# A change to a kernel

A Trainium2 kernel in Tile. Each change is traced through the code before it is run; then its result is given, and at the end why.

## The inputs

From the reference program:

~~~python
D_MODEL = 2048
BATCH = 1
SEQ = 512
DEPTH = 1
PLE_DIM = 256
ATTN_WIDTH = D_MODEL // 2
CONV_WIDTH = D_MODEL - ATTN_WIDTH
HEAD_DIM = 64
N_Q_HEADS = ATTN_WIDTH // HEAD_DIM
N_KV_HEADS = 4
GQA_GROUP = N_Q_HEADS // N_KV_HEADS
KV_WIDTH = N_KV_HEADS * HEAD_DIM
WINDOW = 128
BLOCK = 128
ROT_DIM = HEAD_DIM // 4
ROPE_THETA = 500000.0
CONV_K = 3
CONV_GROUPS = 16
EPS = 1e-6
NEG_INF = -1e30
SEG_WIDTHS = (ATTN_WIDTH, KV_WIDTH, KV_WIDTH, ATTN_WIDTH,
              CONV_WIDTH, CONV_WIDTH, CONV_WIDTH, CONV_WIDTH)
IN_WIDTH = sum(SEG_WIDTHS)
SPLITS = [int(v) for v in np.cumsum(SEG_WIDTHS)[:-1]]
kernel_name = "hymba_swa_sink_shortconv_ple"
_drawn_inputs = setup_inputs
def setup_inputs(seed: int = 0) -> dict:
    key = jax.random.key(seed)
    ks = jax.random.split(key, 16)
    f32 = jnp.float32
    nrm = lambda k, shape, scale: jax.random.normal(k, shape, f32) * scale
    return {
        "x": nrm(ks[0], (BATCH, SEQ, D_MODEL), 1.0),
        "p": nrm(ks[1], (DEPTH, BATCH, SEQ, PLE_DIM), 1.0),
        "norm_gain": 1.0 + nrm(ks[2], (DEPTH, D_MODEL), 0.02),
        "w_in": nrm(ks[3], (DEPTH, D_MODEL, IN_WIDTH), D_MODEL ** -0.5),
        "q_norm_gain": 1.0 + nrm(ks[4], (DEPTH, HEAD_DIM), 0.02),
        "k_norm_gain": 1.0 + nrm(ks[5], (DEPTH, HEAD_DIM), 0.02),
        "attn_sinks": nrm(ks[6], (DEPTH, N_Q_HEADS), 0.5),
        "conv_w": nrm(ks[7], (DEPTH, CONV_K, CONV_WIDTH), CONV_K ** -0.5),
        "w_out": nrm(ks[8], (DEPTH, D_MODEL, D_MODEL), D_MODEL ** -0.5),
        "ple_gate_norm_gain": 1.0 + nrm(ks[9], (DEPTH, D_MODEL), 0.02),
        "w_ple_gate": nrm(ks[10], (DEPTH, D_MODEL, D_MODEL), D_MODEL ** -0.5),
        "b_ple_gate": nrm(ks[11], (DEPTH, D_MODEL), 0.01),
        "w_ple_proj": nrm(ks[12], (DEPTH, PLE_DIM, D_MODEL), PLE_DIM ** -0.5),
        "ple_norm_gain": 1.0 + nrm(ks[13], (DEPTH, D_MODEL), 0.02),
    }
def setup_inputs(seed=0):
    import zlib
    import numpy as np
    out = dict(_drawn_inputs(seed))
    spreads = {}
    factors = {'norm_gain': 3.79,
     'q_norm_gain': 180.33,
     'k_norm_gain': 154.707,
     'attn_sinks': 200.0,
     'ple_gate_norm_gain': 200.0,
     'b_ple_gate': 200.0,
     'ple_norm_gain': 200.0}
    for name, (base, spread) in spreads.items():
        noise = np.random.default_rng([zlib.crc32(name.encode()), seed]).standard_normal(out[name].shape)
        drawn = base * np.exp(spread * noise) if base else spread * noise
        out[name] = __import__('jax').numpy.asarray(drawn.astype(out[name].dtype))
    for name, factor in factors.items():
        out[name] = (out[name] * factor).astype(out[name].dtype)
    return out
~~~

## The kernel

This version passes the check below.

~~~python
from contextlib import ExitStack
import numpy as np
import concourse.bass as bass
import concourse.tile as tile
from concourse import mybir
from concourse._compat import with_exitstack
F32 = mybir.dt.float32
F32R = mybir.dt.float32r
AF = mybir.ActivationFunctionType
ALU = mybir.AluOpType
P = 128
T = 512
D = 2048
KT = D // P
NB = T // P
HD = 64
NH = 16
NKV = 4
ROT = 16
EPS = 1e-6
NEG = -1e30
TQ, TK, TV, TGA, TCB, TCC, TCH, TGC = 0, 8, 10, 12, 20, 28, 36, 44
NIN = 52
def f32(ap):
    return ap.bitcast(F32)
@with_exitstack
def hymba_layer(ctx: ExitStack, tc: tile.TileContext, io):
    nc = tc.nc
    PSUM = bass.MemoryType.PSUM
    ctx.enter_context(tc.manual_schedule(engines={mybir.EngineType.PE}))
    const = ctx.enter_context(tc.tile_pool(name="const", bufs=1))
    big = ctx.enter_context(tc.tile_pool(name="big", bufs=64))
    wraw = ctx.enter_context(tc.tile_pool(name="wraw", bufs=3))
    wsp = ctx.enter_context(tc.tile_pool(name="wsp", bufs=2))
    ps_g = ctx.enter_context(tc.tile_pool(name="ps_g", bufs=2, space=PSUM))
    ps_s = ctx.enter_context(tc.tile_pool(name="ps_s", bufs=1, space=PSUM))
    ps_t = ctx.enter_context(tc.tile_pool(name="ps_t", bufs=2, space=PSUM))
    ps_o = ctx.enter_context(tc.tile_pool(name="ps_o", bufs=1, space=PSUM))
    ps_m = ctx.enter_context(tc.tile_pool(name="ps_m", bufs=1, space=PSUM))
    rowp = ctx.enter_context(tc.tile_pool(name="rowp", bufs=3))
    small = ctx.enter_context(tc.tile_pool(name="small", bufs=4))
    dram = ctx.enter_context(tc.tile_pool(name="dram", bufs=1, space=bass.MemoryType.DRAM))
    def cload(name, shape):
        t = const.tile(shape, F32, name=name)
        nc.gpsimd.dma_start(t, io[name])
        return t
    order = [TQ + i for i in range(8)]
    for i in range(8):
        order += [TCC + i, TCH + i, TCB + i]
    order += [TGA + i for i in range(8)] + [TGC + i for i in range(8)]
    jobs = [io["w_kv"][i] for i in range(8)]
    jobs += [io["w_in"][t, hf] for t in order for hf in range(2)]
    jobs += [io["w_out"][t, hf] for t in range(KT) for hf in range(2)]
    jobs += [io["w_ple_proj"][i] for i in range(4)]
    jobs += [io["w_ple_gate"][t, hf] for t in range(KT) for hf in range(2)]
    raws, splits = {}, {}
    RAW_AHEAD, SPLIT_AHEAD = 2, 1
    def want(i):
        for j in range(min(i + RAW_AHEAD + 1, len(jobs))):
            if j not in raws:
                raws[j] = wraw.tile([P, 8, P], F32, name="raw")
                nc.sync.dma_start(raws[j], jobs[j])
        for j in range(min(i + SPLIT_AHEAD + 1, len(jobs))):
            if j not in splits:
                wh = wsp.tile([P, 8, P], F32R, name="wh")
                wl = wsp.tile([P, 8, P], F32R, name="wl")
                nc.scalar.copy(wh, raws[j])
                nc.vector.tensor_tensor(wl, raws[j], f32(wh), op=ALU.subtract)
                splits[j] = (wh, wl)
        return splits[i]
    def split_tile(src, scale=None, name="s"):
        h = big.tile([P, T], F32R, tag="big", name=name + "h")
        l = big.tile([P, T], F32R, tag="big", name=name + "l")
        if scale is None:
            nc.scalar.copy(h, src)
            nc.vector.tensor_tensor(l, src, f32(h), op=ALU.subtract)
        else:
            nc.scalar.activation(h, src, AF.Copy, scale=scale)
            nc.vector.scalar_tensor_tensor(l, src, scale, f32(h), op0=ALU.mult, op1=ALU.subtract)
        return h, l
    later = []
    clock = [0]
    def at(when, fn):
        later.append((when, len(later), fn))
    def tick():
        clock[0] += 1
        for item in sorted(x for x in later if x[0] <= clock[0]):
            later.remove(item)
            item[2]()
    def flush():
        while later:
            tick()
    def mm3(ps, wh, wl, ah, al, first, last):
        nc.tensor.matmul(ps, wh, ah, start=first, stop=False)
        nc.tensor.matmul(ps, wh, al, start=False, stop=False)
        nc.tensor.matmul(ps, wl, ah, start=False, stop=last)
    job = [0]
    def next_job():
        job[0] += 1
        return want(job[0] - 1)
    def gemm_tile(acts):
        ps = ps_g.tile([P, T], F32, name="psg")
        for hf in range(2):
            wh, wl = next_job()
            for kk in range(8):
                k = hf * 8 + kk
                mm3(ps, wh[:, kk, :], wl[:, kk, :], *acts[k], k == 0, k == KT - 1)
                if kk % 2:
                    tick()
        return ps
    norm_g = const.tile([P, KT], F32, name="norm_gain")
    nc.scalar.dma_start(norm_g, io["norm_gain"])
    start = ExitStack()
    stage = start.enter_context(tc.tile_pool(name="stage", bufs=2))
    xt = []
    for k in range(KT):
        x_k = stage.tile([P, T], F32, name="x", bufs=6)
        nc.scalar.dma_start(x_k, io["x"][k])
        xt.append(x_k)
    ident = cload("ident", [P, P])
    gate_g = cload("ple_gate_norm_gain", [P, KT])
    gate_b = cload("b_ple_gate", [P, KT])
    ple_g = cload("ple_norm_gain", [P, KT])
    ind = cload("ind", [P, 2])
    qg, kg = cload("q_norm_gain", [P, 2]), cload("k_norm_gain", [P, 2])
    sink = cload("attn_sinks", [P, NH])
    convw = cload("conv_w", [P, 3, 8])
    half_neg = const.tile([P, 16], F32, name="half_neg")
    nc.gpsimd.memset(half_neg, -0.5)
    ones2 = const.tile([P, 2], F32, name="ones2")
    nc.gpsimd.memset(ones2, 1.0)
    nsink = const.tile([P, NH], F32, name="nsink")
    nc.vector.tensor_scalar(nsink, sink, -1.0, None, op0=ALU.mult)
    def rstd(src, n, width, out):
        ms = small.tile([P, 16], F32, name="ms")
        nc.vector.tensor_scalar(ms[:, :width], src, 1.0 / n, EPS, op0=ALU.mult, op1=ALU.add)
        nc.gpsimd.tensor_tensor(out, ms[:, :width], half_neg[:, :width], op=ALU.pow)
    def rstd_rows(acc, n, name):
        pm = ps_m.tile([P, T], F32, name="psm")
        for b in range(NB):
            nc.tensor.matmul(pm[:, 2 * b : 2 * b + 2], acc[:, b * P : (b + 1) * P], ones2, start=True, stop=True)
        r = const.tile([P, NB], F32, name="r_" + name)
        rstd(pm[:, 0 : 2 * NB : 2], n, NB, r)
        rb = big.tile([P, NB, P], F32, tag="big", name="rb")
        nc.vector.tensor_copy(rb, r.unsqueeze(2).broadcast_to([P, NB, P]))
        pb = ps_m.tile([P, T], F32, name="psm")
        for b in range(NB):
            nc.tensor.transpose(pb[:, b * P : (b + 1) * P], rb[:, b, :], ident)
        out = rowp.tile([P, T], F32, tag="rows", name="rows_" + name)
        nc.scalar.copy(out, pb)
        return r, out
    acc = stage.tile([P, T], F32, name="acc_x", bufs=1)
    hs = []
    kv_ps = [pool.tile([P, T], F32, name=nm) for pool, nm in ((ps_g, "psg"), (ps_t, "pst")) for _ in range(2)]
    for k in range(KT):
        if k % 2 == 0:
            wh, wl = next_job()
        hs.append(split_tile(xt[k], norm_g[:, k : k + 1], name="hs"))
        for t in range(4):
            b = (k % 2) * 4 + t
            mm3(kv_ps[t], wh[:, b, :], wl[:, b, :], *hs[k], k == 0, k == KT - 1)
        if k == 0:
            nc.scalar.activation(acc, xt[0], AF.Square)
        else:
            sq = stage.tile([P, T], F32, name="sq_x")
            nc.scalar.activation(sq, xt[k], AF.Square)
            nc.vector.tensor_tensor(acc, acc, sq, op=ALU.add)
    want(job[0])
    rx_tok, rx = rstd_rows(acc, D, "x")
    rx2 = rowp.tile([P, T], F32, tag="rows", name="rows_xx")
    nc.vector.tensor_tensor(rx2, rx, rx, op=ALU.mult)
    rx2_tok = const.tile([P, NB], F32, name="rx2_tok")
    nc.vector.tensor_tensor(rx2_tok, rx_tok, rx_tok, op=ALU.mult)
    start.close()
    mixraw = [None] * 16
    with ExitStack() as att:
        tab = att.enter_context(tc.tile_pool(name="tab", bufs=1))
        ap = att.enter_context(tc.tile_pool(name="ap", bufs=2))
        cw = att.enter_context(tc.tile_pool(name="cw", bufs=2))
        mask = tab.tile([P, 2 * P], F32, name="mask")
        nc.gpsimd.dma_start(mask, io["mask"])
        cos = tab.tile([P, T], F32, name="cos")
        sin = tab.tile([P, T], F32, name="sin")
        nc.gpsimd.dma_start(cos, io["cos"])
        nc.gpsimd.dma_start(sin, io["sin"])
        half = ROT // 2
        shuf = [i + half if i < half else i - half if i < ROT else i for i in range(32)]
        vv = tab.tile([P, NB, NKV, 2, HD], F32R, name="vv")
        nscale = tab.tile([P, NB, NH], F32, name="nscale")
        def squares(ps):
            sq = big.tile([P, T], F32, tag="big", name="sqh")
            nc.scalar.activation(sq, ps, AF.Square)
            return sq
        def head_scale(sq, out):
            pm = ps_m.tile([P, T], F32, name="psm")
            for b in range(NB):
                nc.tensor.matmul(pm[:, 2 * b : 2 * b + 2], sq[:, b * P : (b + 1) * P], ind, start=True, stop=True)
            ms = small.tile([P, NB, 2], F32, name="msh")
            sums = pm[:, : 2 * NB].rearrange("p (b h) -> p b h", h=2)
            nc.vector.tensor_tensor(ms, sums, rx2_tok.unsqueeze(2).broadcast_to([P, NB, 2]), op=ALU.mult)
            nc.vector.tensor_scalar(ms, ms, 1.0 / HD, EPS, op0=ALU.mult, op1=ALU.add)
            nc.gpsimd.tensor_tensor(ms, ms, half_neg[:, : 2 * NB].rearrange("p (b h) -> p b h", h=2), op=ALU.pow)
            nc.vector.tensor_tensor(out, ms, rx_tok.unsqueeze(2).broadcast_to([P, NB, 2]), op=ALU.mult)
        def rotate(ps, g):
            t1 = big.tile([P, T], F32, tag="big", name="rot")
            sh = cw.tile([P, T], F32, tag="cw", name="shf", bufs=4)
            nc.vector.stream_shuffle(sh, ps, shuf)
            nc.vector.scalar_tensor_tensor(t1, ps, g[:, 0:1], cos, op0=ALU.mult, op1=ALU.mult)
            nc.vector.scalar_tensor_tensor(sh, sh, g[:, 1:2], sin, op0=ALU.mult, op1=ALU.mult)
            nc.vector.tensor_tensor(t1, t1, sh, op=ALU.add)
            return t1
        khh, kll = [None] * NKV, [None] * NKV
        for t in range(2):
            ps = kv_ps[t]
            sq = squares(ps)
            kr = rotate(ps, kg)
            r = small.tile([P, NB, 2], F32, name="rk")
            def scale_k(sq=sq, r=r):
                head_scale(sq, r)
            def finish_k(t=t, kr=kr, r=r):
                rb = cw.tile([P, NB, 2, HD], F32, tag="cw", name="rkb", bufs=4)
                nc.vector.tensor_copy(rb, r.unsqueeze(3).broadcast_to([P, NB, 2, HD]))
                pb = ps_m.tile([P, T], F32, name="psm")
                for b in range(NB):
                    nc.tensor.transpose(pb[:, b * P : (b + 1) * P], rb[:, b].rearrange("p h d -> p (h d)"), ident)
                nc.vector.tensor_tensor(kr, kr, pb, op=ALU.mult)
                for hf in range(2):
                    j = 2 * t + hf
                    own, oth = slice(hf * HD, hf * HD + HD), slice((1 - hf) * HD, (1 - hf) * HD + HD)
                    khh[j] = big.tile([P, T], F32R, tag="big", name="khh")
                    kll[j] = big.tile([P, T], F32R, tag="big", name="kll")
                    nc.scalar.copy(khh[j][own], kr[own])
                    nc.scalar.copy(khh[j][oth], kr[own])
                    nc.vector.tensor_tensor(kll[j][own], kr[own], f32(khh[j][own]), op=ALU.subtract)
                    nc.vector.tensor_tensor(kll[j][oth], kr[own], f32(khh[j][own]), op=ALU.subtract)
            at(clock[0] + 1, scale_k)
            at(clock[0] + 6, finish_k)
        for t in range(2):
            vt = big.tile([P, T], F32, tag="big", name="vt")
            nc.vector.tensor_tensor(vt, kv_ps[2 + t], rx, op=ALU.mult)
            def finish_v(t=t, vt=vt):
                pb = ps_m.tile([P, T], F32, name="psm")
                for b in range(NB):
                    nc.tensor.transpose(pb[:, b * P : (b + 1) * P], vt[:, b * P : (b + 1) * P], ident)
                src = pb.rearrange("p (b j d) -> p b j d", b=NB, j=2)
                hi, lo = vv[:, :, 2 * t : 2 * t + 2, 0, :], vv[:, :, 2 * t : 2 * t + 2, 1, :]
                nc.scalar.copy(hi, src)
                nc.vector.tensor_tensor(lo, src, f32(hi), op=ALU.subtract)
            at(clock[0] + 2, finish_v)
        qst = [None] * NH
        def q_tile(t):
            ps = gemm_tile(hs)
            head_scale(squares(ps), nscale[:, :, 2 * t : 2 * t + 2])
            qr = rotate(ps, qg)
            for hf in range(2):
                own, oth = slice(hf * HD, hf * HD + HD), slice((1 - hf) * HD, (1 - hf) * HD + HD)
                st = big.tile([P, T], F32R, tag="big", name="qst")
                nc.scalar.copy(st[own], qr[own])
                nc.vector.tensor_tensor(st[oth], qr[own], f32(st[own]), op=ALU.subtract)
                qst[2 * t + hf] = st
        def q_scale(j):
            sl = nscale[:, :, 4 * j : 4 * j + 4]
            nc.vector.tensor_scalar(sl, sl, -(HD**-0.5), None, op0=ALU.mult)
        def attention(j, n, when):
            lo = 0 if n else P
            kw = 2 * P - lo
            cell = {}
            def scores():
                sc = ps_s.tile([P, 4, 2 * P], F32, name="pss")
                for r in range(4):
                    q = qst[4 * j + r][:, n * P : (n + 1) * P]
                    ks = slice(n * P + lo - P, (n + 1) * P)
                    nc.tensor.matmul(sc[:, r, lo:], q, khh[j][:, ks], start=True, stop=False)
                    nc.tensor.matmul(sc[:, r, lo:], q, kll[j][:, ks], start=False, stop=True)
                t = ap.tile([P, 4, 2 * P], F32, name="prob")
                negm = small.tile([P, 4], F32, name="negm")
                sums = small.tile([P, 4], F32, name="sums")
                sk = small.tile([P, 4], F32, name="sk")
                for r in range(4):
                    h = 4 * j + r
                    nc.vector.tensor_tensor_reduce(
                        t[:, r, lo:], sc[:, r, lo:], mask[:, lo:], nscale[:, n, h : h + 1], nsink[:, h : h + 1],
                        ALU.add, ALU.min, negm[:, r : r + 1],
                    )
                for r in range(4):
                    nc.scalar.activation(
                        t[:, r, lo:], t[:, r, lo:], AF.Exp, scale=-1.0, bias=negm[:, r : r + 1],
                        accum_out=sums[:, r : r + 1],
                    )
                nc.vector.tensor_tensor(sk, sink[:, 4 * j : 4 * j + 4], negm, op=ALU.add)
                nc.scalar.activation(sk, sk, AF.Exp)
                nc.vector.tensor_tensor(sums, sums, sk, op=ALU.add)
                nc.vector.reciprocal(sums, sums)
                for r in range(4):
                    nc.vector.tensor_scalar(t[:, r, lo:], t[:, r, lo:], sums[:, r : r + 1], None, op0=ALU.mult)
                cell["t"] = t
            def turn():
                cell["pt"] = []
                for kt in range(lo // P, 2):
                    pt_ = ps_t.tile([P, T], F32, name="pst")
                    for r in range(4):
                        nc.tensor.transpose(
                            pt_[:, r * P : (r + 1) * P], cell["t"][:, r, kt * P : (kt + 1) * P], ident
                        )
                    h = ap.tile([P, T], F32R, name="pth_a", bufs=2)
                    l = ap.tile([P, T], F32R, name="ptl_a", bufs=2)
                    nc.scalar.copy(h, pt_)
                    nc.vector.tensor_tensor(l, pt_, f32(h), op=ALU.subtract)
                    cell["pt"].append((n - 1 + kt, h, l))
            def values():
                po = ps_o.tile([P, 4, P], F32, name="pso")
                pts = cell["pt"]
                for i, (b, h, l) in enumerate(pts):
                    w = vv[:, b, j].rearrange("p s d -> p (s d)")
                    nc.tensor.matmul(po, w, h, start=i == 0, stop=False)
                    nc.tensor.matmul(po, w, l, start=False, stop=i == len(pts) - 1)
                up = cw.tile([P, 4, P], F32, tag="cw", name="up", bufs=4)
                nc.scalar.copy(up[HD:], po[HD:])
                for r in range(4):
                    m = 2 * j + r // 2
                    if mixraw[m] is None:
                        mixraw[m] = big.tile([P, T], F32, tag="big", name="attn")
                    hf = r % 2
                    nc.vector.tensor_tensor(
                        mixraw[m][hf * HD : (hf + 1) * HD, n * P : (n + 1) * P], po[:HD, r, :], up[HD:, r, :], op=ALU.add
                    )
            at(when, scores)
            at(when + 6, turn)
            at(when + 9, values)
        for t in range(8):
            q_tile(t)
            if t % 2:
                q_scale(t // 2)
        t0 = clock[0] + 4
        for u in range(NKV * NB):
            attention(u // NB, u % NB, t0 + 11 * u)
        for i in range(8):
            ps = gemm_tile(hs)
            zc = cw.tile([P, T], F32, tag="cw", name="zc", bufs=4)
            nc.vector.tensor_tensor(zc, ps, rx2, op=ALU.mult)
            ps = gemm_tile(hs)
            u = cw.tile([P, T + 2], F32, tag="u", name="u", bufs=2)
            nc.gpsimd.memset(u[:, 0:2], 0.0)
            nc.vector.tensor_tensor(u[:, 2:], ps, zc, op=ALU.mult)
            y = big.tile([P, T], F32, tag="big", name="yconv")
            nc.vector.tensor_scalar(y, u[:, 0:T], convw[:, 0, i : i + 1], None, op0=ALU.mult)
            for s in (1, 2):
                nc.vector.scalar_tensor_tensor(
                    y, u[:, s : s + T], convw[:, s, i : i + 1], y, op0=ALU.mult, op1=ALU.add
                )
            ps = gemm_tile(hs)
            nc.vector.tensor_tensor(y, ps, y, op=ALU.mult)
            nc.vector.tensor_tensor(y, y, rx, op=ALU.mult)
            mixraw[8 + i] = y
        flush()
        mix = []
        for i in range(16):
            ps = gemm_tile(hs)
            s = cw.tile([P, T], F32, tag="cw", name="gate", bufs=4)
            nc.vector.tensor_tensor(s, ps, rx, op=ALU.mult)
            nc.scalar.activation(s, s, AF.Silu)
            nc.vector.tensor_tensor(s, s, mixraw[i], op=ALU.mult)
            mix.append(split_tile(s, name="mix"))
    fin = ctx.enter_context(tc.tile_pool(name="fin", bufs=2))
    def add_square(total, src, first):
        if first:
            nc.scalar.activation(total, src, AF.Square)
        else:
            sq = fin.tile([P, T], F32, name="sq", bufs=1)
            nc.scalar.activation(sq, src, AF.Square)
            nc.vector.tensor_tensor(total, total, sq, op=ALU.add)
    sum_x2 = rowp.tile([P, T], F32, tag="rows", name="sum_x2")
    x2, x2s = [], []
    for i in range(KT):
        xr = fin.tile([P, T], F32, name="xr", bufs=1)
        nc.sync.dma_start(xr, io["x"][i])
        ps = gemm_tile(mix)
        x2.append(fin.tile([P, T], F32, name="x2", bufs=KT))
        nc.vector.tensor_tensor(x2[i], ps, xr, op=ALU.add)
        x2s.append(split_tile(x2[i], gate_g[:, i : i + 1], name="x2s"))
        add_square(sum_x2, x2[i], i == 0)
    pt = fin.tile([P, 2, T], F32, name="g", bufs=1)
    nc.sync.dma_start(pt, io["p"])
    pts = [split_tile(pt[:, k, :], name="pt") for k in range(2)]
    sum_e = rowp.tile([P, T], F32, tag="rows", name="sum_e")
    es = []
    for i in range(KT):
        if i % 4 == 0:
            wh, wl = next_job()
        ps = ps_g.tile([P, T], F32, name="psg")
        for k in range(2):
            b = (i % 4) * 2 + k
            mm3(ps, wh[:, b, :], wl[:, b, :], *pts[k], k == 0, k == 1)
        es.append(big.tile([P, T], F32, tag="big", name="e"))
        nc.scalar.copy(es[i], ps)
        add_square(sum_e, es[i], i == 0)
    rows = {}
    def norms():
        rows["x2"] = rstd_rows(sum_x2, D, "x2")[1]
        rows["e"] = rstd_rows(sum_e, D, "e")[1]
    at(clock[0] + 3, norms)
    for i in range(KT):
        ps = gemm_tile(x2s)
        nc.vector.scalar_tensor_tensor(
            es[i], es[i], ple_g[:, i : i + 1], rows["e"], op0=ALU.mult, op1=ALU.mult
        )
        g = fin.tile([P, 2, T], F32, name="g", bufs=1)[:, i % 2, :]
        parts = [slice(0, T)] if i < KT - 1 else [slice(0, T // 2), slice(T // 2, T)]
        for c in parts:
            nc.vector.tensor_tensor(g[:, c], ps[:, c], rows["x2"][:, c], op=ALU.mult)
            nc.scalar.activation(g[:, c], g[:, c], AF.Sigmoid, bias=gate_b[:, i : i + 1])
            nc.vector.tensor_tensor(g[:, c], g[:, c], es[i][:, c], op=ALU.mult)
            nc.vector.tensor_tensor(g[:, c], g[:, c], x2[i][:, c], op=ALU.add)
            nc.gpsimd.dma_start(io["out"][i][:, c], g[:, c])
def _layout(inputs):
    a = {k: np.asarray(v) for k, v in inputs.items()}
    def ktiles(w):
        k, n = w.shape
        w = w.reshape(2, k // 256, P, n // P, P).transpose(3, 0, 2, 1, 4)
        return np.ascontiguousarray(w).reshape(n // P, 2, P, k // 256, P)
    def cols(v):
        return np.ascontiguousarray(v.reshape(-1, P).T)
    half = ROT // 2
    partner = np.arange(HD)
    partner[:half], partner[half:ROT] = np.arange(half, ROT), np.arange(half)
    inv = np.power(500000.0, -np.arange(half) * 2.0 / ROT).astype(np.float32)
    ang = (np.arange(T, dtype=np.float32)[None, :] * inv[:, None]).astype(np.float64)
    cos, sin = np.ones((HD, T)), np.zeros((HD, T))
    cos[:half], cos[half:ROT] = np.cos(ang), np.cos(ang)
    sin[:half], sin[half:ROT] = -np.sin(ang), np.sin(ang)
    w_in = ktiles(a["w_in"][0])
    kv = w_in[[TK, TK + 1, TV, TV + 1]].reshape(4, 2, P, 4, 2, P).transpose(1, 3, 2, 4, 0, 5)
    qi, ki = np.arange(P)[:, None], np.arange(P)[None, :]
    wp = a["w_ple_proj"][0].reshape(2, P, 4, 4, P).transpose(2, 1, 3, 0, 4)
    return {
        "x": np.ascontiguousarray(a["x"][0].T).reshape(KT, P, T),
        "p": np.ascontiguousarray(a["p"][0, 0].T.reshape(2, P, T).transpose(1, 0, 2)),
        "w_in": w_in,
        "w_kv": np.ascontiguousarray(kv).reshape(8, P, 8, P),
        "w_out": ktiles(a["w_out"][0]),
        "w_ple_gate": ktiles(a["w_ple_gate"][0]),
        "w_ple_proj": np.ascontiguousarray(wp).reshape(4, P, 8, P),
        "norm_gain": cols(a["norm_gain"][0]),
        "ple_gate_norm_gain": cols(a["ple_gate_norm_gain"][0]),
        "b_ple_gate": cols(a["b_ple_gate"][0]),
        "ple_norm_gain": cols(a["ple_norm_gain"][0]),
        "q_norm_gain": np.stack([np.tile(a["q_norm_gain"][0], 2), np.tile(a["q_norm_gain"][0][partner], 2)], 1),
        "k_norm_gain": np.stack([np.tile(a["k_norm_gain"][0], 2), np.tile(a["k_norm_gain"][0][partner], 2)], 1),
        "attn_sinks": np.tile(a["attn_sinks"], (P, 1)),
        "conv_w": np.ascontiguousarray(a["conv_w"][0].reshape(3, 8, P).transpose(2, 0, 1)),
        "cos": np.tile(cos, (2, 1)).astype(np.float32),
        "sin": np.tile(sin, (2, 1)).astype(np.float32),
        "mask": np.concatenate([np.where(ki > qi, 0.0, NEG), np.where(ki <= qi, 0.0, NEG)], 1).astype(np.float32),
        "ident": np.eye(P, dtype=np.float32),
        "ind": (np.arange(P)[:, None] // HD == np.arange(2)[None, :]).astype(np.float32),
    }
def build(arrays):
    import concourse.bacc as bacc
    nc = bacc.Bacc("TRN2", target_bir_lowering=False, num_devices=1)
    io = {
        n: nc.dram_tensor(f"in_{n}", v.shape, mybir.dt.from_np(v.dtype), kind="ExternalInput").ap()
        for n, v in arrays.items()
    }
    io["out"] = nc.dram_tensor("out_t", (KT, P, T), F32, kind="ExternalOutput").ap()
    with tile.TileContext(nc) as tc:
        hymba_layer(tc, io)
    return nc
def kernel(**inputs):
    from concourse.bass_utils import run_bass_kernel_spmd
    arrays = _layout(inputs)
    nc = build(arrays)
    r = run_bass_kernel_spmd(nc, [{f"in_{n}": v for n, v in arrays.items()}], core_ids=[0])
    out = r.results[0]["out_t"].reshape(D, T)
    return np.ascontiguousarray(out.T).reshape(1, T, D)
~~~

## The check

Each version is built for the chip and then run in the instruction-level simulator with its race detector on. The run must end, and the outputs must be finite and agree with the reference within bounds. A version can fail by a data race, a semaphore race, a deadlock, NaN or inf, wrong values, a read of memory that it has not written, or a refusal by the build. The simulator fills memory that was never written with NaN and refuses most reads of bytes that still belong to an earlier tile. Tile gives a tile its slot at its first write; tiles of one tag take their slots in the order in which the code first writes them, while other ready work may be reordered; a deadlock over slots is found when the kernel is built.

## Change 1, to the kernel above

~~~diff
--- before.py
+++ after.py
@@ -37,7 +37,7 @@
     ps_t = ctx.enter_context(tc.tile_pool(name="ps_t", bufs=2, space=PSUM))
     ps_o = ctx.enter_context(tc.tile_pool(name="ps_o", bufs=1, space=PSUM))
     ps_m = ctx.enter_context(tc.tile_pool(name="ps_m", bufs=1, space=PSUM))
-    rowp = ctx.enter_context(tc.tile_pool(name="rowp", bufs=3))
+    rowp = ctx.enter_context(tc.tile_pool(name="rowp", bufs=4))
     small = ctx.enter_context(tc.tile_pool(name="small", bufs=4))
     dram = ctx.enter_context(tc.tile_pool(name="dram", bufs=1, space=bass.MemoryType.DRAM))
     def cload(name, shape):
@@ -51,8 +51,8 @@
     jobs = [io["w_kv"][i] for i in range(8)]
     jobs += [io["w_in"][t, hf] for t in order for hf in range(2)]
     jobs += [io["w_out"][t, hf] for t in range(KT) for hf in range(2)]
-    jobs += [io["w_ple_proj"][i] for i in range(4)]
-    jobs += [io["w_ple_gate"][t, hf] for t in range(KT) for hf in range(2)]
+    jobs += [io["w_ple_gate"][0, 0]] + [io["w_ple_proj"][i] for i in range(4)] + [io["w_ple_gate"][0, 1]]
+    jobs += [io["w_ple_gate"][t, hf] for t in range(1, KT) for hf in range(2)]
     raws, splits = {}, {}
     RAW_AHEAD, SPLIT_AHEAD = 2, 1
     def want(i):
@@ -108,13 +108,15 @@
                 if kk % 2:
                     tick()
         return ps
+    half_neg = const.tile([P, 16], F32, name="half_neg")
+    nc.vector.memset(half_neg, -0.5)
+    warm = const.tile([P, 1], F32, name="warm")
+    nc.scalar.activation(warm, half_neg[:, :1], AF.Square)
     norm_g = const.tile([P, KT], F32, name="norm_gain")
     nc.scalar.dma_start(norm_g, io["norm_gain"])
-    start = ExitStack()
-    stage = start.enter_context(tc.tile_pool(name="stage", bufs=2))
     xt = []
     for k in range(KT):
-        x_k = stage.tile([P, T], F32, name="x", bufs=6)
+        x_k = big.tile([P, T], F32, tag="big", name="x")
         nc.scalar.dma_start(x_k, io["x"][k])
         xt.append(x_k)
     ident = cload("ident", [P, P])
@@ -125,53 +127,61 @@
     qg, kg = cload("q_norm_gain", [P, 2]), cload("k_norm_gain", [P, 2])
     sink = cload("attn_sinks", [P, NH])
     convw = cload("conv_w", [P, 3, 8])
-    half_neg = const.tile([P, 16], F32, name="half_neg")
-    nc.gpsimd.memset(half_neg, -0.5)
     ones2 = const.tile([P, 2], F32, name="ones2")
     nc.gpsimd.memset(ones2, 1.0)
     nsink = const.tile([P, NH], F32, name="nsink")
-    nc.vector.tensor_scalar(nsink, sink, -1.0, None, op0=ALU.mult)
     def rstd(src, n, width, out):
         ms = small.tile([P, 16], F32, name="ms")
         nc.vector.tensor_scalar(ms[:, :width], src, 1.0 / n, EPS, op0=ALU.mult, op1=ALU.add)
         nc.gpsimd.tensor_tensor(out, ms[:, :width], half_neg[:, :width], op=ALU.pow)
-    def rstd_rows(acc, n, name):
+    def rstd_tokens(acc, n, name):
         pm = ps_m.tile([P, T], F32, name="psm")
         for b in range(NB):
             nc.tensor.matmul(pm[:, 2 * b : 2 * b + 2], acc[:, b * P : (b + 1) * P], ones2, start=True, stop=True)
         r = const.tile([P, NB], F32, name="r_" + name)
         rstd(pm[:, 0 : 2 * NB : 2], n, NB, r)
+        return r
+    def rows_of(r, out):
         rb = big.tile([P, NB, P], F32, tag="big", name="rb")
         nc.vector.tensor_copy(rb, r.unsqueeze(2).broadcast_to([P, NB, P]))
         pb = ps_m.tile([P, T], F32, name="psm")
         for b in range(NB):
             nc.tensor.transpose(pb[:, b * P : (b + 1) * P], rb[:, b, :], ident)
-        out = rowp.tile([P, T], F32, tag="rows", name="rows_" + name)
         nc.scalar.copy(out, pb)
-        return r, out
-    acc = stage.tile([P, T], F32, name="acc_x", bufs=1)
+    acc = rowp.tile([P, T], F32, tag="rows", name="acc_x")
     hs = []
-    kv_ps = [pool.tile([P, T], F32, name=nm) for pool, nm in ((ps_g, "psg"), (ps_t, "pst")) for _ in range(2)]
+    k_ps = ps_s.tile([P, 4, 2 * P], F32, name="pss").rearrange("p (t a) b -> p t (a b)", t=2)
+    kv_ps = [k_ps[:, 0], k_ps[:, 1]] + [ps_t.tile([P, T], F32, name="pst") for _ in range(2)]
     for k in range(KT):
         if k % 2 == 0:
             wh, wl = next_job()
         hs.append(split_tile(xt[k], norm_g[:, k : k + 1], name="hs"))
-        for t in range(4):
-            b = (k % 2) * 4 + t
-            mm3(kv_ps[t], wh[:, b, :], wl[:, b, :], *hs[k], k == 0, k == KT - 1)
+        b = (k % 2) * 4
+        for i, (w, a) in enumerate(((wh, hs[k][0]), (wh, hs[k][1]), (wl, hs[k][0]))):
+            for t in range(4):
+                nc.tensor.matmul(
+                    kv_ps[t], w[:, b + t, :], a, start=k == 0 and i == 0, stop=k == KT - 1 and i == 2
+                )
         if k == 0:
             nc.scalar.activation(acc, xt[0], AF.Square)
         else:
-            sq = stage.tile([P, T], F32, name="sq_x")
+            sq = big.tile([P, T], F32, tag="big", name="sq_x")
             nc.scalar.activation(sq, xt[k], AF.Square)
             nc.vector.tensor_tensor(acc, acc, sq, op=ALU.add)
     want(job[0])
-    rx_tok, rx = rstd_rows(acc, D, "x")
+    nc.vector.tensor_scalar(nsink, sink, -1.0, None, op0=ALU.mult)
+    tok = {}
+    rx = rowp.tile([P, T], F32, tag="rows", name="rows_x")
     rx2 = rowp.tile([P, T], F32, tag="rows", name="rows_xx")
-    nc.vector.tensor_tensor(rx2, rx, rx, op=ALU.mult)
     rx2_tok = const.tile([P, NB], F32, name="rx2_tok")
-    nc.vector.tensor_tensor(rx2_tok, rx_tok, rx_tok, op=ALU.mult)
-    start.close()
+    def x_tokens():
+        tok["x"] = rstd_tokens(acc, D, "x")
+        nc.vector.tensor_tensor(rx2_tok, tok["x"], tok["x"], op=ALU.mult)
+    def x_rows():
+        rows_of(tok["x"], rx)
+        nc.vector.tensor_tensor(rx2, rx, rx, op=ALU.mult)
+    at(clock[0] + 2, x_tokens)
+    at(clock[0] + 6, x_rows)
     mixraw = [None] * 16
     with ExitStack() as att:
         tab = att.enter_context(tc.tile_pool(name="tab", bufs=1))
@@ -200,7 +210,7 @@
             nc.vector.tensor_tensor(ms, sums, rx2_tok.unsqueeze(2).broadcast_to([P, NB, 2]), op=ALU.mult)
             nc.vector.tensor_scalar(ms, ms, 1.0 / HD, EPS, op0=ALU.mult, op1=ALU.add)
             nc.gpsimd.tensor_tensor(ms, ms, half_neg[:, : 2 * NB].rearrange("p (b h) -> p b h", h=2), op=ALU.pow)
-            nc.vector.tensor_tensor(out, ms, rx_tok.unsqueeze(2).broadcast_to([P, NB, 2]), op=ALU.mult)
+            nc.vector.tensor_tensor(out, ms, tok["x"].unsqueeze(2).broadcast_to([P, NB, 2]), op=ALU.mult)
         def rotate(ps, g):
             t1 = big.tile([P, T], F32, tag="big", name="rot")
             sh = cw.tile([P, T], F32, tag="cw", name="shf", bufs=4)
@@ -233,11 +243,12 @@
                     nc.scalar.copy(khh[j][oth], kr[own])
                     nc.vector.tensor_tensor(kll[j][own], kr[own], f32(khh[j][own]), op=ALU.subtract)
                     nc.vector.tensor_tensor(kll[j][oth], kr[own], f32(khh[j][own]), op=ALU.subtract)
-            at(clock[0] + 1, scale_k)
-            at(clock[0] + 6, finish_k)
+            at(clock[0] + 7 + 2 * t, scale_k)
+            at(clock[0] + 12 + 2 * t, finish_k)
         for t in range(2):
             vt = big.tile([P, T], F32, tag="big", name="vt")
-            nc.vector.tensor_tensor(vt, kv_ps[2 + t], rx, op=ALU.mult)
+            def scale_v(t=t, vt=vt):
+                nc.vector.tensor_tensor(vt, kv_ps[2 + t], rx, op=ALU.mult)
             def finish_v(t=t, vt=vt):
                 pb = ps_m.tile([P, T], F32, name="psm")
                 for b in range(NB):
@@ -246,11 +257,17 @@
                 hi, lo = vv[:, :, 2 * t : 2 * t + 2, 0, :], vv[:, :, 2 * t : 2 * t + 2, 1, :]
                 nc.scalar.copy(hi, src)
                 nc.vector.tensor_tensor(lo, src, f32(hi), op=ALU.subtract)
-            at(clock[0] + 2, finish_v)
+            at(clock[0] + 8 + t, scale_v)
+            at(clock[0] + 16 + 2 * t, finish_v)
         qst = [None] * NH
         def q_tile(t):
             ps = gemm_tile(hs)
-            head_scale(squares(ps), nscale[:, :, 2 * t : 2 * t + 2])
+            sq = squares(ps)
+            def scale_q():
+                head_scale(sq, nscale[:, :, 2 * t : 2 * t + 2])
+                if t % 2:
+                    q_scale(t // 2)
+            at(clock[0] + 3, scale_q)
             qr = rotate(ps, qg)
             for hf in range(2):
                 own, oth = slice(hf * HD, hf * HD + HD), slice((1 - hf) * HD, (1 - hf) * HD + HD)
@@ -329,9 +346,7 @@
             at(when + 9, values)
         for t in range(8):
             q_tile(t)
-            if t % 2:
-                q_scale(t // 2)
-        t0 = clock[0] + 4
+        t0 = clock[0] + 6
         for u in range(NKV * NB):
             attention(u // NB, u % NB, t0 + 11 * u)
         for i in range(8):
@@ -370,7 +385,25 @@
             nc.scalar.activation(sq, src, AF.Square)
             nc.vector.tensor_tensor(total, total, sq, op=ALU.add)
     sum_x2 = rowp.tile([P, T], F32, tag="rows", name="sum_x2")
-    x2, x2s = [], []
+    sum_e = rowp.tile([P, T], F32, tag="rows", name="sum_e")
+    x2, x2s, es, pts = [], [], [], []
+    def e_tile(i):
+        if i % 4 == 0:
+            cell["w"] = next_job()
+        wh, wl = cell["w"]
+        if not pts:
+            for k in range(2):
+                pt = big.tile([P, T], F32, tag="big", name="pt")
+                nc.scalar.dma_start(pt, io["p"][k])
+                pts.append(split_tile(pt, name="pts"))
+        ps = ps_t.tile([P, T], F32, name="pst")
+        for k in range(2):
+            b = (i % 4) * 2 + k
+            mm3(ps, wh[:, b, :], wl[:, b, :], *pts[k], k == 0, k == 1)
+        es.append(big.tile([P, T], F32, tag="big", name="e"))
+        nc.scalar.copy(es[i], ps)
+        add_square(sum_e, es[i], i == 0)
+    cell = {}
     for i in range(KT):
         xr = fin.tile([P, T], F32, name="xr", bufs=1)
         nc.sync.dma_start(xr, io["x"][i])
@@ -379,32 +412,24 @@
         nc.vector.tensor_tensor(x2[i], ps, xr, op=ALU.add)
         x2s.append(split_tile(x2[i], gate_g[:, i : i + 1], name="x2s"))
         add_square(sum_x2, x2[i], i == 0)
-    pt = fin.tile([P, 2, T], F32, name="g", bufs=1)
-    nc.sync.dma_start(pt, io["p"])
-    pts = [split_tile(pt[:, k, :], name="pt") for k in range(2)]
-    sum_e = rowp.tile([P, T], F32, tag="rows", name="sum_e")
-    es = []
+    rows = {n: rowp.tile([P, T], F32, tag="rows", name="rows_" + n) for n in ("x2", "e")}
+    def fin_tokens():
+        tok["x2"] = rstd_tokens(sum_x2, D, "x2")
+        tok["e"] = rstd_tokens(sum_e, D, "e")
+    def fin_rows():
+        rows_of(tok["x2"], rows["x2"])
+        rows_of(tok["e"], rows["e"])
     for i in range(KT):
-        if i % 4 == 0:
-            wh, wl = next_job()
-        ps = ps_g.tile([P, T], F32, name="psg")
-        for k in range(2):
-            b = (i % 4) * 2 + k
-            mm3(ps, wh[:, b, :], wl[:, b, :], *pts[k], k == 0, k == 1)
-        es.append(big.tile([P, T], F32, tag="big", name="e"))
-        nc.scalar.copy(es[i], ps)
-        add_square(sum_e, es[i], i == 0)
-    rows = {}
-    def norms():
-        rows["x2"] = rstd_rows(sum_x2, D, "x2")[1]
-        rows["e"] = rstd_rows(sum_e, D, "e")[1]
-    at(clock[0] + 3, norms)
+        at(clock[0] + 4, lambda i=i: e_tile(i))
+    at(clock[0] + 5, fin_tokens)
+    at(clock[0] + 9, fin_rows)
     for i in range(KT):
         ps = gemm_tile(x2s)
+        flush() if i == 0 else None
         nc.vector.scalar_tensor_tensor(
             es[i], es[i], ple_g[:, i : i + 1], rows["e"], op0=ALU.mult, op1=ALU.mult
         )
-        g = fin.tile([P, 2, T], F32, name="g", bufs=1)[:, i % 2, :]
+        g = fin.tile([P, T], F32, name="g", bufs=2)
         parts = [slice(0, T)] if i < KT - 1 else [slice(0, T // 2), slice(T // 2, T)]
         for c in parts:
             nc.vector.tensor_tensor(g[:, c], ps[:, c], rows["x2"][:, c], op=ALU.mult)
@@ -434,7 +459,7 @@
     wp = a["w_ple_proj"][0].reshape(2, P, 4, 4, P).transpose(2, 1, 3, 0, 4)
     return {
         "x": np.ascontiguousarray(a["x"][0].T).reshape(KT, P, T),
-        "p": np.ascontiguousarray(a["p"][0, 0].T.reshape(2, P, T).transpose(1, 0, 2)),
+        "p": np.ascontiguousarray(a["p"][0, 0].T.reshape(2, P, T)),
         "w_in": w_in,
         "w_kv": np.ascontiguousarray(kv).reshape(8, P, 8, P),
         "w_out": ktiles(a["w_out"][0]),
~~~

### Trace

1. The diff, hunk by hunk.
 - `rowp` goes from 3 to 4 buffers (SBUF, +2048 B).
 - `jobs`: the four `w_ple_proj` jobs move between the two halves of `w_ple_gate[0]`.
 - `half_neg` moves to a VectorE memset and a new `warm` tile is added. `stage` goes, and `x` moves to tag `big`.
 - `rstd_rows` splits into `rstd_tokens` and `rows_of`. `acc` moves to tag `rows`, `sq_x` to `big`, K's PSUM to `ps_s`; V's stays in `ps_t`. The matmul loop is reordered. `nsink` is later. `x_tokens` and `x_rows` are deferred.
 - `head_scale` reads `tok["x"]`. The K, V and Q scale work is deferred to new ticks, and `t0` becomes `clock[0] + 6`.
 - Tail: `e_tile` runs inside the first gate gemm in `ps_t`; `fin_tokens` and `fin_rows` are deferred; `g` becomes `[P, T]` with 2 buffers. `p` is laid out as `[2, P, T]`.

2. Does SBUF still fit? In bytes per partition, padded to 32: `big` 131072, `wraw` 12288, `wsp` 16384, `rowp` 8192. `const` is 512 (ident) + 8 tiles of 64 (three gate tiles and norm gain, sink, half_neg, nsink make 7, so 448) + 96 (convw) + 9 tiles of 32 (ind, qg, kg, ones2, warm, r_x, rx2_tok, r_x2, r_e; 288) = 1344. The count of 8 is corrected to 7 by the list. `small` is 4 × 224 = 896. The base is 170176.
 `tab` is 1024 + 4096 + 8192 + 256 = 13568; `ap` is 8192 + 4096 + 4096 = 16384; `cw` is 8192 + 2 × 2080 = 12352. The sum is 212480. The Trainium skill's SBUF page gives 224 KiB less 16 KiB of descriptor scratch, which is about 208 KiB (about 212,800). The margin is about 350 B. `fin` needs 32768 + 2048 + 2048 + 4096 = 40960, below the 42304 of the attention pools.

3. PSUM: `ps_g` 2, `ps_s` 2 (4 × 256 × 4 = 4096 B), `ps_t` 2, `ps_o` 1, `ps_m` 1 make 8 banks, unchanged. `rearrange("p (t a) b -> p t (a b)", t=2)` gives two 512-column runs of 2048 B each, so K tile 0 and K tile 1 have a bank each.

4. Do the interleaved KV groups clear each other's bits? `start=k == 0 and i == 0` fires once for each t, and the four t lie in four banks. By the Trainium skill's PSUM page a first matmul clears only the bank holding its output. At k=7 nothing starts; at k=15, i=2 all four stop. The three products `wh*ah`, `wh*al`, `wl*ah` remain.

5. Tag `big` in the first phase: 16 `x`, 32 `hs`, 15 `sq_x` total 63 of 64, so not even one release is needed. Afterwards only 32 `hs` stay.

6. Are the deferred reads behind their writers? The KV phase does not tick, so the clock is 0 when the items are queued. `x_tokens` runs at 2 and sets `tok["x"]` and `rx2_tok`; `x_rows` at 6 writes `rx`, `rx2`; `scale_k` at 7 and 9; `scale_v` at 8 and 9; `finish_k` at 12 and 14; `finish_v` at 16 and 18. `q_tile(0)` covers ticks 1 to 8, and its `scale_q` is queued for 11. Each reader comes after its writer in program order. `vt` is written in `scale_v`, before `finish_v` transposes it.

7. Can the in-order PE stall for ever on `ps_t`, held by V until tick 9? The next user is `turn` of unit 0 at 70 + 6 = 76. `ps_s` is read by `squares` and `rotate` directly after the KV loop, and the next `pss` is at 70. `ps_g` is free for `q_tile(0)`. Each `ps_m` tile is written and then read inside one closure, so its single slot is passed along in order.

8. The last `scale_q` (t=7) is queued at 64 + 3 = 67 and contains `q_scale(3)`; `t0` is 70. `q_scale(j)` runs after both head pairs 2j and 2j+1 are written, since it follows the odd t. Here `t` is a parameter of `q_tile`, so no late binding arises.

9. `big` during attention: 32 `hs` + 8 K + 16 `qst` = 56 at tick 64. Unit 0 `values` at 79 adds 2, `y` at 80 adds 1: 59. At 103 unit 3's scores release 4 `qst` and 2 K. Mid-way, at 152, the count is 52; at 248 it is 48. The last `values` is at 70 + 165 + 9 = 244, before the conv end at 256. In the gate phase tile i needs 32 + 2(i+1) + (15−i), which is 64 at i=15 with `mixraw[15]` already consumed into `s`. The output phase ends at 32 `mix` + 32 `x2s` = 64. It fits.

10. Is the job order right at the tail? `gemm_tile(x2s)` takes `w_ple_gate[0, 0]`, then ticks at kk=1, 3, 5, 7. The fourth tick runs all 16 `e_tile`, after the last use of that half's `wh`, `wl`. `e_tile` 0, 4, 8, 12 take proj 0 to 3; hf=1 then takes `w_ple_gate[0, 1]`. This equals the new list. Split buffers: proj0 is split ahead beside gate 0; at `e_tile(0)` proj1 takes gate 0's slot, whose readers are all earlier on PE; at `e_tile(12)` the second gate half takes proj2's. No cycle forms.

11. `cell = {}` is assigned after `def e_tile` but before any call, and attention's `cell` is its own local. `if not pts` is tested once, on the first call, and both halves are loaded from `io["p"][k]`, shape `[128, 512]`, matching the contiguous new layout. `big` then holds 32 + 2 + 4 + 16, plus `rb`: below 64.

12. Does anything read `rows` early? `fin_tokens` is at +5, after `sum_e` is complete at +4. `fin_rows` is at +9, yet a gemm has 8 ticks; `flush() if i == 0` performs the ninth before `rows["e"]` is read. Tag `rows` is written in the order acc_x, rows_x, rows_xx, sum_x2, sum_e, rows_x2, rows_e. The fifth needs acc_x, last read in `x_tokens`; the sixth and seventh need `rx` and `rx2`, both dead after the gate phase.

13. Operands: `warm` is a ScalarE SBUF write from the memset `half_neg`; the pow on GpSimd still takes SBUF only; `pst` for e is read by ScalarE alone. `nsink` is written before the first scores. `g` rotates over two slots, each held until its output DMA.

14. Weighing: no fault emerged. The riskiest access is the read of `rows["e"]` whose writer sits one tick past the gemm; `flush() if i == 0 else None` closes it. The remaining doubt is the SBUF margin of about 350 bytes. The forecast is that the build accepts it and the values agree.

Verdict before the run: it passes the check (chance of passing: 88 in 100).

### Result

The version passed the check.

## Why change 1 passed

A near version deadlocked:

~~~text
DeadlockException: Deadlock detected!
Tile x2sh_5788 (needed by I-5790, InstActivation from kernel.py::79) is waiting for a slot of tag 'big' of pool 'big' (bufs=64); all of that tag's slots are held by e_5198, e_5208, e_5220, e_5232, e_5538, e_5550, e_5562, e_5574, mixh_3842, mixh_3911, mixh_3980, mixh_4049, mixh_4118, mixh_4187, mixh_4256, mixh_4325, mixh_4394, mixh_4463, mixh_4532, mixh_4601, mixh_4670, mixh_4739, mixh_4808, mixh_4877, mixl_3843, mixl_3912, mixl_3981, mixl_4050, mixl_4119, mixl_4188, mixl_4257, mixl_4326, mixl_4395, mixl_4464, mixl_4533, mixl_4602, mixl_4671, mixl_4740, mixl_4809, mixl_4878, pth_4889, pth_4893, [cut]
[cut]
~~~

From that version to this one (the hunks that bear on the fault; one other is left out):

~~~diff
--- before.py
+++ after.py
@@ -51,8 +51,7 @@
     jobs = [io["w_kv"][i] for i in range(8)]
     jobs += [io["w_in"][t, hf] for t in order for hf in range(2)]
-    for t in range(KT):
-        jobs += [io["w_out"][t, hf] for hf in range(2)]
-        jobs += [io["w_ple_proj"][t // 4]] if t % 4 == 3 else []
-    jobs += [io["w_ple_gate"][t, hf] for t in range(KT) for hf in range(2)]
+    jobs += [io["w_out"][t, hf] for t in range(KT) for hf in range(2)]
+    jobs += [io["w_ple_gate"][0, 0]] + [io["w_ple_proj"][i] for i in range(4)] + [io["w_ple_gate"][0, 1]]
+    jobs += [io["w_ple_gate"][t, hf] for t in range(1, KT) for hf in range(2)]
     raws, splits = {}, {}
     RAW_AHEAD, SPLIT_AHEAD = 2, 1
@@ -386,15 +385,17 @@
             nc.scalar.activation(sq, src, AF.Square)
             nc.vector.tensor_tensor(total, total, sq, op=ALU.add)
-    pt = fin.tile([P, 2, T], F32, name="g", bufs=1)
-    nc.sync.dma_start(pt, io["p"])
-    pts = [split_tile(pt[:, k, :], name="pt") for k in range(2)]
     sum_x2 = rowp.tile([P, T], F32, tag="rows", name="sum_x2")
     sum_e = rowp.tile([P, T], F32, tag="rows", name="sum_e")
-    x2, x2s, es = [], [], []
+    x2, x2s, es, pts = [], [], [], []
     def e_tile(i):
         if i % 4 == 0:
             cell["w"] = next_job()
         wh, wl = cell["w"]
-        ps = ps_o.tile([P, T], F32, name="pso")
+        if not pts:
+            for k in range(2):
+                pt = big.tile([P, T], F32, tag="big", name="pt")
+                nc.scalar.dma_start(pt, io["p"][k])
+                pts.append(split_tile(pt, name="pts"))
+        ps = ps_t.tile([P, T], F32, name="pst")
         for k in range(2):
             b = (i % 4) * 2 + k
@@ -412,7 +413,4 @@
         x2s.append(split_tile(x2[i], gate_g[:, i : i + 1], name="x2s"))
         add_square(sum_x2, x2[i], i == 0)
-        if i % 4 == 3:
-            for k in range(i - 3, i + 1):
-                e_tile(k)
     rows = {n: rowp.tile([P, T], F32, tag="rows", name="rows_" + n) for n in ("x2", "e")}
     def fin_tokens():
@@ -422,12 +420,15 @@
         rows_of(tok["x2"], rows["x2"])
         rows_of(tok["e"], rows["e"])
-    at(clock[0] + 3, fin_tokens)
-    at(clock[0] + 7, fin_rows)
+    for i in range(KT):
+        at(clock[0] + 4, lambda i=i: e_tile(i))
+    at(clock[0] + 5, fin_tokens)
+    at(clock[0] + 9, fin_rows)
     for i in range(KT):
         ps = gemm_tile(x2s)
+        flush() if i == 0 else None
         nc.vector.scalar_tensor_tensor(
             es[i], es[i], ple_g[:, i : i + 1], rows["e"], op0=ALU.mult, op1=ALU.mult
         )
-        g = fin.tile([P, 2, T], F32, name="g", bufs=1)[:, i % 2, :]
+        g = fin.tile([P, T], F32, name="g", bufs=2)
         parts = [slice(0, T)] if i < KT - 1 else [slice(0, T // 2), slice(T // 2, T)]
         for c in parts:
~~~

A tight place is tag `big` while `gemm_tile(mix)` runs. All 32 `mix` tiles stay live until the last of those products, and each output tile adds two `x2s`. While the product for i=15 runs that makes 32 + 30 = 62 of `bufs=64`; the last two `x2s` are written only after that product, when `mix` is dead.

Only two slots are left there for anything else. The version needs neither, by queuing the e work with `at(clock[0] + 4, lambda i=i: e_tile(i))`, which fires inside the first `gemm_tile(x2s)`, after the last reader of `mix`. `pt` and `pts` are first written there too, under `if not pts:`. Then 32 x2s + 2 pt + 4 pts + 16 e = 54, plus `rb`.

The near version split `pt` before the output loop and ran `e_tile(k)` after every fourth tile. Its message prints 16 `mixh`, 16 `mixl`, eight `e` and two `pth`; the cut part is likely two `ptl` and 20 `x2s`. That is 32 + 8 + 4 + 20 = 64, so `x2sh_5788` is likely the tile for i=10. The `e` tiles wait for the gate loop and the `mix` tiles for later products. Those products stand in the in-order PE stream behind `e_tile(8)` to `e_tile(11)`, whose copies out of the single `ps_o` slot wait for `big` slots themselves.

The rule comes from the code and the message: a tag has `bufs` slots, each held until its tile's last use, for the `big` tiles here its last reader. The job list follows the same move.

On a chip. No chip run of this version is shown, and a pass in the simulator leaves that open.

The trace in hindsight. The forecast was right. Step 9 decided it with "32 mix + 32 x2s = 64", and steps 10 and 11 put the e tiles after `mix` is dead. Step 14 ranked the `flush()` line as riskiest, though the count of tag `big` is what the near version broke.

Step 9: "32 hs + 8 K + 16 qst = 56 at tick 64" leaves out the `sqh` tile of t=7, which `scale_q` reads at tick 67; the count is 57 until then. Its two counts of 64 are one and two too high: the last `mix` pair is written after the last reader of `hs`, and the last `x2s` pair after the last reader of `mix`, so the peaks are 32 + 30 + 1 = 63 and 32 + 30 = 62. The conclusion that they fit stands.

Step 11: "`if not pts` is tested once" is false: each of the 16 calls tests it, and its body runs on the first.

The result settles the SBUF margin of about 350 bytes for the build.

To carry over. When work that allocates from a shared tag is moved between phases, count that tag's live tiles at the end of the longest-lived reader's phase, here 32 `mix` plus 30 `x2s`, and check that the moved tiles fit in the slots left or are first written after those readers.
